# Attention probability transposes regrouped into 64-row halves across paired PSUM banks

A Trainium2 kernel in Tile, reviewed for correctness before it was run.

## The reference

~~~python
import jax
import jax.numpy as jnp
from jax import lax
import numpy as np
D_MODEL = 1024
BATCH = 1
SEQ = 256
DEPTH = 2
CTX_LEN = 256
GRID_W = 64
CONV_DIM = 512
CONV_K = 31
NA_HEADS = 8
HEAD_DIM = 64
NA_DIM = NA_HEADS * HEAD_DIM
NA_KH_MAX = 8
NA_KW = 16
ROPE_THETA = 10000.0
FFN_DIM = 2816
FFN_CONV_K = 3
N_BRANCH = 2
EPS = 1e-6
GLU_END = 2 * CONV_DIM
QKV_END = GLU_END + 3 * NA_DIM
IN_DIM = QKV_END + N_BRANCH * D_MODEL
kernel_name = "hybrid_conformer_natten_dit_trunk"
def rmsnorm(x, g):
    xf = x.astype(jnp.float32)
    y = xf * lax.rsqrt(jnp.mean(xf * xf, axis=-1, keepdims=True) + EPS)
    return (y * g.astype(jnp.float32)).astype(x.dtype)
def layernorm(x, g, b):
    xf = x.astype(jnp.float32)
    mu = jnp.mean(xf, axis=-1, keepdims=True)
    var = jnp.mean(jnp.square(xf - mu), axis=-1, keepdims=True)
    y = (xf - mu) * lax.rsqrt(var + EPS)
    return (y * g.astype(jnp.float32) + b.astype(jnp.float32)).astype(x.dtype)
def modulate(h, shift, scale):
    return h * (1 + scale) + shift
def dwconv1d(x, w, b):
    k, ch = w.shape
    y = lax.conv_general_dilated(
        x, w.astype(x.dtype)[:, None, :], window_strides=(1,),
        padding=[(k // 2, k // 2)],
        dimension_numbers=("NWC", "WIO", "NWC"),
        feature_group_count=ch)
    return y + b
def split_heads(t):
    b, l, _ = t.shape
    return t.reshape(b, l, NA_HEADS, HEAD_DIM).transpose(0, 2, 1, 3)
def merge_heads(t):
    b, h, l, d = t.shape
    return t.transpose(0, 2, 1, 3).reshape(b, l, h * d)
def rope_2d(x, pos_row, pos_col):
    half = HEAD_DIM // 2
    inv_freq = ROPE_THETA ** (-jnp.arange(0, half, 2, dtype=jnp.float32) / half)
    def rot(xa, pos):
        ang = pos[:, None] * inv_freq[None, :]
        cos, sin = jnp.cos(ang), jnp.sin(ang)
        x1, x2 = jnp.split(xa.astype(jnp.float32), 2, axis=-1)
        return jnp.concatenate([x1 * cos - x2 * sin, x1 * sin + x2 * cos], axis=-1)
    out = jnp.concatenate([rot(x[..., :half], pos_row), rot(x[..., half:], pos_col)], axis=-1)
    return out.astype(x.dtype)
def conv_branch(p_glu, dw, dw_b, ln_g, ln_b, w_o):
    a, g = jnp.split(p_glu, 2, axis=-1)
    u = a * jax.nn.sigmoid(g)
    u = dwconv1d(u, dw, dw_b)
    u = jax.nn.silu(layernorm(u, ln_g, ln_b))
    return u @ w_o
def neighbourhood_attention(q, k, v, k_ctx, v_ctx, rpb):
    b, h, l, dh = q.shape
    rows = l // GRID_W
    kh = min(NA_KH_MAX, rows)
    n_win = kh * NA_KW
    qg = q.reshape(b, h, rows, GRID_W, dh)
    kg = k.reshape(b, h, rows, GRID_W, dh)
    vg = v.reshape(b, h, rows, GRID_W, dh)
    cols = jnp.arange(GRID_W)
    col_start = jnp.clip(cols - NA_KW // 2, 0, GRID_W - NA_KW)
    col_idx = col_start[:, None] + jnp.arange(NA_KW)[None, :]
    dc_idx = col_idx - cols[:, None] + (NA_KW - 1)
    scale = HEAD_DIM ** -0.5
    def row_block(r):
        row_start = jnp.clip(r - kh // 2, 0, rows - kh)
        q_r = lax.dynamic_index_in_dim(qg, r, axis=2, keepdims=False)
        k_band = lax.dynamic_slice_in_dim(kg, row_start, kh, axis=2)
        v_band = lax.dynamic_slice_in_dim(vg, row_start, kh, axis=2)
        k_win = k_band[:, :, :, col_idx]
        v_win = v_band[:, :, :, col_idx]
        s_win = jnp.einsum("bhqd,bhiqjd->bhqij", q_r, k_win,
                           preferred_element_type=jnp.float32) * scale
        dr_idx = row_start + jnp.arange(kh) - r + (NA_KH_MAX - 1)
        bias = rpb[:, dr_idx[None, :, None], dc_idx[:, None, :]]
        s_win = s_win + bias[None].astype(jnp.float32)
        s_ctx = jnp.einsum("bhqd,bhcd->bhqc", q_r, k_ctx,
                           preferred_element_type=jnp.float32) * scale
        s = jnp.concatenate([s_win.reshape(b, h, GRID_W, n_win), s_ctx], axis=-1)
        p = jax.nn.softmax(s, axis=-1).astype(v.dtype)
        p_win = p[..., :n_win].reshape(b, h, GRID_W, kh, NA_KW)
        p_ctx = p[..., n_win:]
        return (jnp.einsum("bhqij,bhiqjd->bhqd", p_win, v_win)
                + jnp.einsum("bhqc,bhcd->bhqd", p_ctx, v_ctx))
    out = lax.map(row_block, jnp.arange(rows))
    return out.transpose(1, 2, 0, 3, 4).reshape(b, h, l, dh)
def context_attention(q, k, v):
    s = jnp.einsum("bhqd,bhkd->bhqk", q, k, preferred_element_type=jnp.float32) * (HEAD_DIM ** -0.5)
    p = jax.nn.softmax(s, axis=-1).astype(v.dtype)
    return jnp.einsum("bhqk,bhkd->bhqd", p, v)
def gated_merge(p_gate, y_conv, y_attn, w_o):
    g_conv, g_attn = jnp.split(jax.nn.sigmoid(p_gate), 2, axis=-1)
    return (g_conv * y_conv + g_attn * y_attn) @ w_o
def conv_ffn(h, w_up, dw, dw_b, w_down):
    u = dwconv1d(h @ w_up, dw, dw_b)
    a, g = jnp.split(u, 2, axis=-1)
    return (jax.nn.silu(g) * a) @ w_down
def setup_inputs(seed: int = 0) -> dict:
    key = jax.random.key(seed)
    ks = jax.random.split(key, 24)
    n = jax.random.normal
    f32 = jnp.float32
    D = D_MODEL
    return {
        "x": n(ks[0], (BATCH, SEQ, D), f32),
        "c": n(ks[1], (BATCH, D), f32),
        "ctx": n(ks[2], (BATCH, CTX_LEN, D), f32),
        "c_ctx": n(ks[3], (D,), f32),
        "w_ada": n(ks[4], (DEPTH, D, 6 * D), f32) * (0.5 * D ** -0.5),
        "b_ada": n(ks[5], (DEPTH, 6 * D), f32) * 0.02,
        "norm1_g": 1.0 + 0.02 * n(ks[6], (DEPTH, D), f32),
        "w_in": n(ks[7], (DEPTH, D, IN_DIM), f32) * D ** -0.5,
        "conv_dw": n(ks[8], (DEPTH, CONV_K, CONV_DIM), f32) * CONV_K ** -0.5,
        "conv_dw_b": n(ks[9], (DEPTH, CONV_DIM), f32) * 0.02,
        "conv_ln_g": 1.0 + 0.02 * n(ks[10], (DEPTH, CONV_DIM), f32),
        "conv_ln_b": n(ks[11], (DEPTH, CONV_DIM), f32) * 0.02,
        "w_conv_out": n(ks[12], (DEPTH, CONV_DIM, D), f32) * CONV_DIM ** -0.5,
        "na_rpb": n(ks[13], (DEPTH, NA_HEADS, 2 * NA_KH_MAX - 1, 2 * NA_KW - 1), f32) * 0.1,
        "w_na_out": n(ks[14], (DEPTH, NA_DIM, D), f32) * NA_DIM ** -0.5,
        "w_out": n(ks[15], (DEPTH, D, D), f32) * D ** -0.5,
        "norm2_g": 1.0 + 0.02 * n(ks[16], (DEPTH, D), f32),
        "w_up": n(ks[17], (DEPTH, D, 2 * FFN_DIM), f32) * D ** -0.5,
        "ffn_dw": n(ks[18], (DEPTH, FFN_CONV_K, 2 * FFN_DIM), f32) * FFN_CONV_K ** -0.5,
        "ffn_dw_b": n(ks[19], (DEPTH, 2 * FFN_DIM), f32) * 0.02,
        "w_down": n(ks[20], (DEPTH, FFN_DIM, D), f32) * FFN_DIM ** -0.5,
        "final_norm_g": 1.0 + 0.02 * n(ks[21], (D,), f32),
    }
def reference(x, c, ctx, c_ctx, w_ada, b_ada, norm1_g, w_in, conv_dw, conv_dw_b, conv_ln_g,
              conv_ln_b, w_conv_out, na_rpb, w_na_out, w_out, norm2_g, w_up, ffn_dw, ffn_dw_b,
              w_down, final_norm_g):
    L = x.shape[1]
    t = jnp.arange(L)
    pos_row = (t // GRID_W).astype(jnp.float32)
    pos_col = (t % GRID_W).astype(jnp.float32)
    xc = ctx
    s_lat = jax.nn.silu(c)
    s_ctx = jax.nn.silu(c_ctx)
    for l in range(DEPTH):
        last = l == DEPTH - 1
        mod = (s_lat @ w_ada[l] + b_ada[l])[:, None, :]
        sh1, sc1, g1, sh2, sc2, g2 = jnp.split(mod, 6, axis=-1)
        mod_c = s_ctx @ w_ada[l] + b_ada[l]
        csh1, csc1, cg1, csh2, csc2, cg2 = jnp.split(mod_c, 6, axis=-1)
        h = modulate(rmsnorm(x, norm1_g[l]), sh1, sc1)
        hc = modulate(rmsnorm(xc, norm1_g[l]), csh1, csc1)
        p = h @ w_in[l]
        if last:
            kv_c = hc @ w_in[l][:, GLU_END + NA_DIM:QKV_END]
            k_c, v_c = (split_heads(u) for u in jnp.split(kv_c, 2, axis=-1))
        else:
            pc = hc @ w_in[l]
            q_c, k_c, v_c = (split_heads(u) for u in jnp.split(pc[..., GLU_END:QKV_END], 3, axis=-1))
        q, k, v = (split_heads(u) for u in jnp.split(p[..., GLU_END:QKV_END], 3, axis=-1))
        q = rope_2d(q, pos_row, pos_col)
        k = rope_2d(k, pos_row, pos_col)
        y_conv = conv_branch(p[..., :GLU_END], conv_dw[l], conv_dw_b[l], conv_ln_g[l],
                             conv_ln_b[l], w_conv_out[l])
        y_attn = merge_heads(neighbourhood_attention(q, k, v, k_c, v_c, na_rpb[l])) @ w_na_out[l]
        x = x + g1 * gated_merge(p[..., QKV_END:], y_conv, y_attn, w_out[l])
        h2 = modulate(rmsnorm(x, norm2_g[l]), sh2, sc2)
        x = x + g2 * conv_ffn(h2, w_up[l], ffn_dw[l], ffn_dw_b[l], w_down[l])
        if not last:
            yc_conv = conv_branch(pc[..., :GLU_END], conv_dw[l], conv_dw_b[l], conv_ln_g[l],
                                  conv_ln_b[l], w_conv_out[l])
            yc_attn = merge_heads(context_attention(q_c, k_c, v_c)) @ w_na_out[l]
            xc = xc + cg1 * gated_merge(pc[..., QKV_END:], yc_conv, yc_attn, w_out[l])
            hc2 = modulate(rmsnorm(xc, norm2_g[l]), csh2, csc2)
            xc = xc + cg2 * conv_ffn(hc2, w_up[l], ffn_dw[l], ffn_dw_b[l], w_down[l])
    return rmsnorm(x, final_norm_g)
_drawn_inputs = setup_inputs
def setup_inputs(seed=0):
    import zlib
    import numpy as np
    out = dict(_drawn_inputs(seed))
    spreads = {}
    factors = {'norm1_g': 8.0,
     'conv_dw_b': 8.0,
     'conv_ln_g': 8.0,
     'conv_ln_b': 8.0,
     'na_rpb': 8.0,
     'norm2_g': 6.84,
     'ffn_dw_b': 7.105,
     'final_norm_g': 2.748}
    for name, (base, spread) in spreads.items():
        noise = np.random.default_rng([zlib.crc32(name.encode()), seed]).standard_normal(out[name].shape)
        drawn = base * np.exp(spread * noise) if base else spread * noise
        out[name] = jnp.asarray(drawn.astype(out[name].dtype))
    for name, factor in factors.items():
        out[name] = (out[name] * factor).astype(out[name].dtype)
    return out
~~~

## The kernel before

This version passed the check below.

Parts that the change does not touch are left out, as marked.

~~~python
from contextlib import ExitStack
import concourse.bass as bass
import concourse.tile as tile
from concourse import mybir
from concourse._compat import with_exitstack
from concourse.masks import make_identity
F32 = mybir.dt.float32
F32R = mybir.dt.float32r
BF16 = mybir.dt.bfloat16
AF = mybir.ActivationFunctionType
ALU = mybir.AluOpType
AX = mybir.AxisListType
P = 128
D = 1024
KD = D // P
DEPTH = 2
S = 256
GW = 64
HEADS = 8
HD = 64
CONV = 512
KC = CONV // P
TAPS = 31
PAD = TAPS // 2
FFN = 2816
KF = FFN // P
EPS = 1e-6
MASKED = -1.0e30
UW = 1024
LAT, CTX = slice(0, S), slice(S, 2 * S)
BADA, N1G, DW, DWB, LNG, LNB, N2G, FDW, FDB, NPAR = 0, 48, 56, 180, 184, 188, 192, 200, 332, 376
U_GLU0, U_V, U_IN, U_NA, U_CO, U_WO, U_UP, U_DN = 0, 2, 6, 36, 40, 44, 52, 96
NU = 118
T_GLU, T_Q, T_K, T_GATE = 0, 6, 10, 14
SWAP16 = [(i + 16) % 32 for i in range(32)]
@with_exitstack
def trunk(ctx: ExitStack, tc: tile.TileContext, xt, cvec, crow, wall, wada, params, bias_t, rope_t, out):
    nc = tc.nc
    pe, act, dve, pool, sp = nc.tensor, nc.scalar, nc.vector, nc.gpsimd, nc.sync
    PS = bass.MemoryType.PSUM
    cp = ctx.enter_context(tc.tile_pool(name="const", bufs=1))
    xp = ctx.enter_context(tc.tile_pool(name="x", bufs=1))
    wp = ctx.enter_context(tc.tile_pool(name="w", bufs=1))
    hp = ctx.enter_context(tc.tile_pool(name="h", bufs=1))
    tp = ctx.enter_context(tc.tile_pool(name="tmp", bufs=1))
    psp = ctx.enter_context(tc.tile_pool(name="ps", bufs=1, space=PS))
# ... lines 47 to 50 left out
    BANKS = {"main": 4, "sc": 2, "pt": 1, "po": 1}
    def psum(tag="main"):
        return psp.tile([P, 512], F32, tag=tag, bufs=BANKS[tag], name=nm(tag))
    def tmp(w=512):
        return tp.tile([P, w], F32, tag="t", bufs=5, name=nm("t"))
    def small(shape, tag, bufs=2):
        return tp.tile(shape, F32, tag=tag, bufs=bufs, name=nm(tag))
    def sl(w, i):
        return w[:, i * P : (i + 1) * P]
    side = []
# ... lines 61 to 80 left out
    ea0 = start.enter_context(tc.tile_pool(name="ea0", bufs=1))
    cv = cp.tile([P, KD, 2], F32, name="cv")
    act.dma_start(cv, cvec)
    par = cp.tile([P, DEPTH * NPAR + KD], F32, name="par")
    act.dma_start(par[:, :DW], params[:, :DW])
    ident = cp.tile([P, P], F32, name="ident")
    make_identity(nc, ident)
    one = cp.tile([P, 1], F32, name="one")
    dve.memset(one, 1.0)
    act.activation(small([P, 1], "wb", 4), one, AF.Silu)
    mhalf = cp.tile([P, 4], F32, name="mhalf")
    dve.memset(mhalf, -0.5)
    sil = ea0.tile([P, 2 * KD + 32], F32, name="sil")
    dve.memset(sil, 0.0)
    act.activation(sil[:, : 2 * KD], cv.rearrange("p k s -> p (k s)"), AF.Silu)
    warm = psum("sc")
    def busy(n):
        for _ in range(n):
            mm = pe.matmul(sl(warm, 0), ident, ident, start=True, stop=True)
        return mm
    queue = [busy(14)]
# ... lines 102 to 107 left out
    def raw_unit(src, r=None):
        r = wp.tile([P, UW], F32, tag="raw", bufs=4, name=nm("raw")) if r is None else r
        lastdma[0] = sp.dma_start(r, src)
        return r
    def wparts(l, u, at=None, cuts=2):
        r = wp.tile([P, UW], F32, tag="raw", bufs=4, name=nm("raw"))
        hi = (at or wp).tile([P, UW], F32R, tag="whi", bufs=4, name=nm("whi"))
        lo = (at or wp).tile([P, UW], F32R, tag="wlo", bufs=4, name=nm("wlo"))
# ... lines 116 to 118 left out
        def split(c):
            act.copy(hi[:, c], r[:, c])
            dve.tensor_tensor(lo[:, c], r[:, c], hi[:, c].bitcast(F32), ALU.subtract)
        def more():
# ... lines 123 to 130 left out
    def cols(w, i):
        return sl(w[0], i), sl(w[1], i)
    def mm3(ps, w, xh, xl, start, stop):
        pe.matmul(ps, w[0], xh, start=start, stop=False)
        pe.matmul(ps, w[0], xl, start=False, stop=False)
        pe.matmul(ps, w[1], xh, start=False, stop=stop)
    def group(ps, ws, xh, xl, c):
        n = len(ws)
# ... lines 139 to 147 left out
    mods = [cp.tile([P, 6 * KD, 2], F32, name=f"mod{l}") for l in range(DEPTH)]
    def ada_half(ps, u, r):
        for g in range(4):
            mm = pe.matmul(
                ps[32 * g : 32 * g + 32, :S], sil[:, 8 * u + 2 * g : 8 * u + 2 * g + 32], r[:, g * S : (g + 1) * S],
                start=u == 0, stop=u == 1,
            )
        return mm
    def ada_products(l, j, bank, place=lambda: None):
        ps = psum(bank)
        for u in range(2):
            ada_half(ps, u, raw_unit(wada[l, 2 * j + u], place()))
        return ps
    lastev = [None]
    def ada_rows(ps):
        ev = tmp()[:, :S]
        lastev[0] = act.copy(ev, ps[:, :S])
        return ev
    def ada_sums(l, j, ev):
        n = slice(j, j + 9, 8) if l == 0 and j < 8 else slice(2 * j, 2 * j + 2)
        pt = psum("pt")
        for i in range(2):
            mm = pe.transpose(sl(pt, i), sl(ev, i), ident)
        m = mods[l][:, n, :]
        dve.tensor_reduce(m, pt[:, :S].rearrange("p (i g s) -> p i s g", i=2, g=4)[:, :, 0:2, :], AX.X, ALU.add)
        b = par[:, l * NPAR + BADA : l * NPAR + BADA + 6 * KD][:, n].unsqueeze(2).to_broadcast([P, 2, 2])
        dve.tensor_tensor(m, m, b, ALU.add)
# ... lines 175 to 183 left out
    def across(pool_, s, **kw):
        t = pool_.tile([P, D], F32, name=nm("sb"), **kw)
# ... lines 186 to 190 left out
    def ada_dots(l, tiles, sb, place=lambda: None):
        left = 0
        for n in tiles:
# ... lines 194 to 197 left out
            r = raw_unit(wada[l, n], place())
            for s, v in enumerate(sb):
                dve.tensor_tensor_reduce(
                    tmp().bitcast(BF16), r, v, 1.0, pr(l, BADA + n, 1), ALU.mult, ALU.add, mods[l][:, n, s : s + 1]
# ... lines 202 to 212 left out
    def gain(l, part, off, k, ns=2):
        if (l, part) not in gains:
            gains[l, part] = cp.tile([P, KD, 2], F32, name=f"gain{l}_{part}")
# ... lines 216 to 218 left out
    x = [xp.tile([P, 2 * S], F32, name=f"x{k}") for k in range(KD)]
    class SumSq:
# ... lines 221 to 224 left out
        def add(self, src, last=False):
            T = self.T
            if self.n == 0:
                act.activation(self.acc[:, :T], src, AF.Square)
            elif last and T == S and self.apart:
                q = tmp()[:, :T]
                dve.tensor_tensor(q, src, src, ALU.mult)
                self.parts.append(q)
            else:
                q = tmp()[:, :T]
                act.activation(q, src, AF.Square)
                if last and self.apart:
                    self.parts.append(q)
# ... lines 238 to 240 left out
    def sum_squares(n, T, apart=False):
        at = tp.tile([P, 512], F32, tag="ss", name=nm("ss"))
        return [SumSq(T, at[:, i * T : (i + 1) * T], apart) for i in range(n)]
    def rstd(ss, n, bank):
        nt = ss.T // P
        pt = psum("pt")
        for i, p in enumerate(ss.parts):
            for t in range(nt):
                pe.matmul(
                    pt[:, t : t + 1], sl(p, t), one, start=i == 0 and t == 0, stop=i == len(ss.parts) - 1,
                    skip_group_check=True,
                )
        return (yield from root(pt, nt, n, bank))
    def root(pt, nt, n, bank):
        red = small([P, nt], "red")
        mid = dve.tensor_scalar(red, pt[:, :nt], 1.0 / n, EPS, ALU.mult, ALU.add)
        rs = small([P, nt], "rs")
        pool.tensor_tensor(rs, red, mhalf[:, :nt], ALU.pow)
        yield mid
        yield
        pb = psum(bank)
        for t in range(nt):
            pe.transpose(sl(pb, t), rs[:, t : t + 1].to_broadcast([P, P]), ident)
        return pb
    def h_tiles():
        return [[hp.tile([P, 2 * S + 2], F32R, tag=f"h{i}{k}", name=nm("h")) for k in range(KD)] for i in range(2)]
# ... lines 267 to 272 left out
            a, b = gains[l, scale][:, k, s : s + 1], mod(l, shift, k, s)
            dve.scalar_tensor_tensor(y[:, c], x[k][:, c], a, pb[:, o : o + S], ALU.mult, ALU.mult)
            high = act.activation(hi[:, c], y[:, c], AF.Identity, bias=b)
            low = dve.scalar_tensor_tensor(lo[:, c], y[:, c], b, hi[:, c].bitcast(F32), ALU.add, ALU.subtract)
        return high, low
    def norm(l, acc, scale, shift, goff, h, streams, rest=0):
        for _ in range(rest):
            yield
        pb = yield from rstd(acc, D, "po")
        for k in range(KD):
            if streams[0] == 0:
                gain(l, scale, goff, k, 1 if l == DEPTH - 1 and scale == 4 else 2)
        for k in range(KD):
            modulated(l, pb, scale, shift, k, h, streams)
            if k % 2:
                yield
    HALF = [slice(0, HD), slice(HD, P)]
    class Attention:
        def __init__(self, l, eb, T, V, oh, ol):
            self.l, self.eb, self.T, self.V, self.oh, self.ol = l, eb, T, V, oh, ol
            self.todo, self.soft, self.pv, self.n, self.at = [], [], [], 0, 0
            self.ctx, self.pairs, self.last = [], 0, None
        def pair(self, j, q, k, bt, last):
            self.pairs, self.last = self.pairs + 1, last
            self.todo.append((self.n, LAT, [(j, qt, q, k, bt) for qt in range(2)]))
            if self.T > S:
                self.ctx.append((j, None, q, k, None))
                if len(self.ctx) == 2:
                    self.todo.append((self.n, CTX, self.ctx))
                    self.ctx = []
        def busy(self):
            return self.todo or self.soft or self.pv
        def ahead(self, j):
            while any(it[0] <= j for _, _, its in self.todo for it in its):
                self.step(True)
        def run(self):
            while True:
                self.step()
                yield
        def step(self, now=False):
            self.n += 1
            since = self.n - self.at
            if not now and (since < (4 if self.todo else 3 if self.soft else 2) or not self.todo and self.pairs < 4):
                return
            if self.todo and not now and self.n - self.todo[0][0] < 2:
                return
            self.at = self.n
            pv, self.pv = self.pv, []
            soft, self.soft = self.soft, []
            for what, its, pps in soft:
                with tc.issue_after(self.last.ins), tc.issue_after(self.done.ins):
                    self.turn(what, its, pps)
            for work in pv:
                self.values(*work, "sc" if work[0] == CTX and not (soft or self.todo) else "po")
            if self.todo:
                _, what, its = self.todo.pop(0)
                outs = [self.products(it, [psum(t) for t in tags]) for it, tags in zip(its, (("sc", "sc"), ("pt", "main")))]
                self.soft.append((what, its, [(self.scores if what == LAT else self.ctx_scores)(it, o) for it, o in zip(its, outs)]))
        def product(self, out, q, k, c, d):
            for n, (a, b) in enumerate(((0, 0), (0, 1), (1, 0))):
                for o, r in zip(out, HALF):
                    pe.matmul(o, q[r, a, c], k[r, b, d], start=n == 0, stop=n == 2)
        def products(self, it, out):
            j, qt, q, k, bt = it
            if qt is not None:
                self.product(out, q, k, slice(qt * P, (qt + 1) * P), slice(0, 2 * S))
            else:
                for t in range(2):
                    self.product([ps[:, t * S : (t + 1) * S] for ps in out], q, k, slice(S + t * P, S + (t + 1) * P), CTX)
            return out
        def scores(self, it, out):
            qt, bt = it[1], it[-1]
            pps = []
            for i, ps in enumerate(out):
                mx = small([P, 1], "mx")
                p2, b2 = ps.rearrange("p (a k) -> p a k", a=2), bt[:, 2 * qt + i :: 4 - 2 * qt - i, :]
                dve.tensor_tensor_reduce(p2, p2, b2, -1.0, 3.0e38, ALU.add, ALU.min, mx)
                pp = self.eb.tile([P, 512], F32, tag="pp", bufs=4, name=nm("pp"))
                sm = small([P, 1], "sm")
                self.exp = act.activation(pp, ps, AF.Exp, bias=mx, scale=-1.0, accum_out=sm)
                ri = small([P, 1], "ri")
                dve.reciprocal(ri, sm)
                self.done = act.mul(pp, pp, ri)
                pps.append(pp)
            return pps
        def ctx_scores(self, it, out):
            pps = []
            for ps in out:
                mx = small([P, 2], "mx2")
                dve.tensor_reduce(mx, ps.rearrange("p (q k) -> p q k", q=2), AX.X, ALU.max, negate=True)
                pp = self.eb.tile([P, 512], F32, tag="pp", bufs=4, name=nm("pp"))
                sm = small([P, 2], "sm2")
                for t in range(2):
                    c = slice(t * S, (t + 1) * S)
                    self.exp = act.activation(pp[:, c], ps[:, c], AF.Exp, bias=mx[:, t : t + 1], accum_out=sm[:, t : t + 1])
                ri = small([P, 2], "ri2")
                dve.reciprocal(ri, sm)
                for t in range(2):
                    c = slice(t * S, (t + 1) * S)
                    self.done = act.mul(pp[:, c], pp[:, c], ri[:, t : t + 1])
                pps.append(pp)
            return pps
        def turn(self, what, its, pps):
            pts = [self.eb.tile([P, 4, S], F32, tag="pT", bufs=4, name=nm("pT")) for _ in range(2)]
            for n, tags in enumerate((("sc", "sc"), ("pt", "main"))):
                for i, pp in enumerate(pps[n]):
                    pt = psum(tags[i])
                    if what == LAT:
                        for kt in range(4):
                            pe.transpose(sl(pt, kt), sl(pp, kt), ident)
                        act.copy(pts[i][:, :, n * P : (n + 1) * P], pt.rearrange("p (k q) -> p k q", k=4))
                    else:
                        for t in range(2):
                            for kt in range(2):
                                pe.transpose(pt[:, kt * S + t * P : kt * S + (t + 1) * P], sl(pp, 2 * t + kt), ident)
                        act.copy(pts[i][:, 2 * n : 2 * n + 2, :], pt.rearrange("p (k q) -> p k q", k=2))
            js = [its[0][0]] if what == LAT else [it[0] for it in its]
            self.pv.append((what, js, pts))
        def values(self, what, js, pts, bank):
            po = psum(bank)
            kts = range(4) if what == LAT else range(2, 4)
            for n, j in enumerate(js):
                c = slice(n * S, (n + 1) * S)
                for kt in kts:
                    for i in range(2):
                        h = 2 * j + i
                        pe.matmul(
                            po[i * HD : (i + 1) * HD, c], self.V[kt][:, h * HD : (h + 1) * HD],
                            pts[i][:, 2 * n + kt - kts[0], :], start=kt == kts[0], stop=kt == kts[-1],
                        )
            for n, j in enumerate(js):
                c = slice(n * S, (n + 1) * S)
                act.copy(self.oh[j][:, what], po[:, c])
                dve.tensor_tensor(self.ol[j][:, what], po[:, c], self.oh[j][:, what].bitcast(F32), ALU.subtract)
    sums0 = psum("pt")
    def sum0(q, first, last):
        for t in range(4):
            mm = pe.matmul(sums0[:, t : t + 1], sl(q, t), one, start=first and t == 0, stop=last, skip_group_check=True)
        return mm
    ada0 = psum("po")
    for k in range(KD):
        sp.dma_start(x[k], xt[k])
        q = tmp()
        if k < KD - 1:
            act.activation(q, x[k], AF.Square)
        else:
            act.activation(q[:, LAT], x[k][:, LAT], AF.Square)
            dve.tensor_tensor(q[:, CTX], x[k][:, CTX], x[k][:, CTX], ALU.mult)
        if k >= KD - 2:
            queued(sum0, q, False, k == KD - 1)
        elif k % 2:
            dve.tensor_tensor(q, q, prev, ALU.add)
            queued(sum0, q, k == 1, False)
            queued(busy, 3)
        prev = q
        if k >= KD - 3 and k != KD - 2:
            ra = raw_unit(wada[0, k // (KD - 1)])
            if k < KD - 1:
                queued(ada_half, ada0, 0, ra)
    queued(ada_half, ada0, 1, ra)
    h1 = h_tiles()
    for l in range(DEPTH):
        last = l == DEPTH - 1
        NS = 1 if last else 2
        T = NS * S
        ALL = slice(0, T)
        with ExitStack() if last else start as e1a:
            ea = e1a.enter_context(tc.tile_pool(name=f"ea{l}", bufs=1)) if last else ea0
            cb = [ea.tile([P, NS, S], F32, name=f"cb{l}_{j}") for j in range(KC)]
            oh = [ea.tile([P, T], F32R, name=f"oh{l}_{j}") for j in range(4)]
            ol = [ea.tile([P, T], F32R, name=f"ol{l}_{j}") for j in range(4)]
            rope = ea.tile([P, 2, S], F32, name=f"rope{l}")
            NU_ = KC if last else 2
            us = [ea.tile([P, NS, S + 2 * PAD], F32, name=f"u{l}_{i}") for i in range(NU_)]
            for u in us:
                pool.memset(u, 0.0)
            gates = []
            def new_gate(pool_, n):
                g = pool_.tile([P, T], F32, name=f"g{l}_{n}")
                gates.append(g)
                return g
            taps = []
            def conv_tap(j, t):
                w = par[:, l * NPAR + DW + j * TAPS + t : l * NPAR + DW + j * TAPS + t + 1]
                src = us[j % NU_][:, :, t : t + S]
                if t == 0:
                    dve.tensor_scalar(cb[j], src, w, pr(l, DWB + j, 1), ALU.mult, ALU.add)
                else:
                    dve.scalar_tensor_tensor(cb[j], src, w, cb[j], ALU.mult, ALU.add)
            rate = [0]
            def conv_run():
                while True:
                    for _ in range(rate[0]):
                        if taps:
                            conv_tap(*taps.pop(0))
                    yield
            def glu(j, pa, pg):
                while taps and taps[0][0] <= j - NU_:
                    conv_tap(*taps.pop(0))
                sg = tmp()
                act.activation(sg[:, :T], pg[:, :T], AF.Sigmoid)
                dve.tensor_tensor(
                    us[j % NU_][:, :, PAD : PAD + S],
                    pa[:, :T].rearrange("p (s t) -> p s t", s=NS),
                    sg[:, :T].rearrange("p (s t) -> p s t", s=NS), ALU.mult,
                )
                taps.extend((j, t) for t in range(TAPS))
            def in_group(t, c, tag="main"):
                return group(psum(tag), unit8(l, U_IN + t), *h1, c)
            def glu_groups(j):
                pa = in_group(T_GLU + 2 * (j - 1), ALL)
                pg = in_group(T_GLU + 2 * (j - 1) + 1, ALL)
                glu(j, pa, pg)
            raw_gates = []
            def gate(pool_, n, raw=True):
                ps = in_group(T_GATE + n, ALL)
                g = new_gate(pool_, n)
                if raw:
                    act.copy(g, ps[:, :T])
                    raw_gates.append(g)
                else:
                    act.activation(g, ps[:, :T], AF.Sigmoid)
            with ExitStack() as e1b:
                eb = e1b.enter_context(tc.tile_pool(name=f"eb{l}", bufs=1))
                V = [eb.tile([P, CONV], F32, name=f"V{l}_{t}") for t in range(4)]
                att = Attention(l, eb, T, V, oh, ol)
                def v_tile(pv, w, k, toks, parts=range(3)):
                    i = k % 2
                    for t in toks:
                        c = slice(t * P, (t + 1) * P)
                        b = slice(i * 512, (i + 1) * 512)
                        for n in parts:
                            pe.matmul(
                                pv[t], h1[n == 1][k][:, c], w[n == 2][:, b], start=k + n == 0, stop=k == KD - 1 and n == 2
                            )
                if l == 0:
                    pv = [psum() for _ in range(4)]
                    places = [0]
                    def place():
                        places[0] += 1
                        if places[0] % 2:
                            return eb.tile([P, UW], F32, tag="q", bufs=2, name=nm("raw"))
                        return eb.tile([P, UW], F32, tag="k", bufs=2, name=nm("raw"))
# ... lines 516 to 518 left out
                    rv = wp.tile([P, UW], F32, tag="raw", bufs=4, name=nm("raw"))
                    wv = [wp.tile([P, UW], F32R, tag=t, bufs=4, name=nm(t)) for t in ("whi", "wlo")]
# ... lines 521 to 524 left out
                    wg = [wp.tile([P, UW], F32R, tag=t, bufs=4, name=nm(t)) for t in ("whi", "wlo")]
                    with tc.issue_after(lastev[0].ins):
                        act.copy(wv[0][:, cuts[0]], rv[:, cuts[0]])
                    def low_part(w, r, c):
                        dve.tensor_tensor(w[1][:, c], r[:, c], w[0][:, c].bitcast(F32), ALU.subtract)
                    def more():
                        act.copy(wg[0][:, cuts[0]], rg[:, cuts[0]])
                        act.copy(pb, ps)
                        act.copy(wv[0][:, cuts[1]], rv[:, cuts[1]])
                        act.copy(wg[0][:, cuts[1]], rg[:, cuts[1]])
                        for w, r, c in ((wv, rv, cuts[0]), (wg, rg, cuts[0]), (wv, rv, cuts[1])):
                            low_part(w, r, c)
# ... lines 537 to 542 left out
                    pb = tp.tile([P, 512], F32, tag="ss", name="rstd0")
                    pg0 = [psum("sc") for _ in range(2)]
                    wgs = {0: wg}
                    parts0 = [(k, i) for k in range(KD) for i in range(2)]
# ... lines 547 to 581 left out
                else:
                    sp.dma_start(rope, rope_t)
                    pg0 = [psum("sc") for _ in range(2)]
                    for uu in range(2):
                        wg = wunit(l, U_GLU0 + uu)
# ... lines 587 to 596 left out
                def qk(j):
                    att.ahead(j - 2)
                    bt = eb.tile([P, 5, S], F32, tag="bias", bufs=2 if last else 1, name=nm("bias"))
                    both = []
                    for what in range(2):
                        w = T if what == 0 else 2 * S
                        sc = HD ** -0.5 if what == 0 else 1.0
                        ps = in_group((T_Q, T_K)[what] + j, slice(0, w))
                        if what == 0:
                            with tc.issue_after(lastdma[0].ins):
                                sp.dma_start(bt, bias_t[l, j])
                        r1, r2 = tmp(), tmp()
                        dve.tensor_tensor(r1[:, LAT], ps[:, LAT], rope[:, 0, :], ALU.mult)
                        dve.stream_shuffle(r2[:, LAT], ps[:, LAT], SWAP16)
                        dve.tensor_tensor(r2[:, LAT], r2[:, LAT], rope[:, 1, :], ALU.mult)
                        dve.tensor_tensor(r1[:, LAT], r1[:, LAT], r2[:, LAT], ALU.add)
                        f = eb.tile([P, 2, w], F32R, tag="qk"[what], bufs=2, name=nm("qk"))
                        for src, c in ((r1, LAT), (ps, CTX))[: w // S]:
                            act.activation(f[:, 0, c], src[:, c], AF.Identity, scale=sc)
                            end = dve.scalar_tensor_tensor(
                                f[:, 1, c], src[:, c], sc, f[:, 0, c].bitcast(F32), ALU.mult, ALU.subtract
                            )
                        both.append(f)
                    att.pair(j, *both, bt, end)
                if l == 0:
                    for t in range(4):
                        act.copy(V[t], pv[t])
                    qk(0)
                    arun = att.run()
# ... lines 626 to 629 left out
                else:
                    wvs = [wunit(l, U_V + uu) for uu in range(4)]
                    for half in range(2):
                        pv = {t: psum() for t in (2 * half, 2 * half + 1)}
                        for k in range(KD):
                            v_tile(pv, wvs[k // 2], k, pv)
                            if k % 2:
                                slot()
                        for t, p in pv.items():
                            act.copy(V[t], p)
                    glu_groups(2)
                    rate[0] = 3
# ... lines 642 to 660 left out
            with ExitStack() as e1c:
                ec = e1c.enter_context(tc.tile_pool(name=f"ec{l}", bufs=1))
# ... lines 663 to 670 left out
                sh_ = [ec.tile([P, T], F32R, name=f"sh{l}_{j}") for j in range(KC)]
                sl_ = [ec.tile([P, T], F32R, name=f"sl{l}_{j}") for j in range(KC)]
                def layer_norm():
# ... lines 674 to 680 left out
                    sm = tp.tile([P, 512], F32, tag="ss", name=nm("ss"))
# ... lines 682 to 684 left out
                    yield
                    pm = psum("po")
                    pe.matmul(pm[:, :T], one.to_broadcast([P, P]), sm[:, :T], start=True, stop=True)
                    (s2,) = sum_squares(1, T)
                    for j in range(KC):
# ... lines 690 to 694 left out
                    for j in range(KC):
# ... lines 696 to 699 left out
                        dve.scalar_tensor_tensor(flat[j], flat[j], b, sg[:, :T], ALU.add, ALU.mult)
                        act.copy(sh_[j], flat[j])
                        dve.tensor_tensor(sl_[j], flat[j], sh_[j].bitcast(F32), ALU.subtract)
                        yield
# ... lines 704 to 713 left out
                def branch(base, xh, xl):
                    for n in range(0, KD, 2):
                        w = wunit(l, base + n // 2)
                        for i in range(2):
                            yield n + i, group(psum(), [cols(w, 4 * i + k) for k in range(KC)], xh, xl, ALL)
                for n, pa in branch(U_NA, oh, ol):
                    dve.tensor_tensor(gates[KD + n], pa[:, :T], gates[KD + n], ALU.mult)
                finish(ln)
                pace[0] = 0.0
                for n, pc in branch(U_CO, sh_, sl_):
                    t = tmp()[:, :T]
                    dve.tensor_tensor(t, pc[:, :T], gates[n], ALU.mult)
                    dve.tensor_tensor(t, t, gates[KD + n], ALU.add)
                    act.copy(z[0][n][:, :T], t)
                    dve.tensor_tensor(z[1][n][:, :T], t, z[0][n][:, :T].bitcast(F32), ALU.subtract)
                def residual(ss_, ps, part, n, s, off):
# ... lines 730 to 733 left out
                RAW = slice(S, 2 * S + 2)
                def plain(k):
                    hi, lo = z[0][k][:, CTX], z[1][k][:, CTX]
                    g = gains[l, 4][:, k, 0:1]
                    lastev[0] = act.activation(hi, x[k][:, LAT], AF.Identity, scale=g)
                    dve.scalar_tensor_tensor(lo, x[k][:, LAT], g, hi.bitcast(F32), ALU.mult, ALU.subtract)
                def plain_shift(k):
                    hi, lo = (z[i][k][:, 2 * S : 2 * S + 2] for i in range(2))
                    b = mod(l, 3, k, 0).to_broadcast([P, 2])
                    act.copy(hi, b)
                    dve.tensor_tensor(lo, b, hi.bitcast(F32), ALU.subtract)
                if not last:
# ... lines 746 to 751 left out
                NB = KD if last else KD // 2
                for n in range(NB):
                    ps = group(psum(), unit8(l, U_WO + n), *z, ALL)
                    for s in range(NS):
                        residual(sss[s], ps, 2, n, s, s * S)
# ... lines 757 to 762 left out
                for s in range(NS if held else 0):
                    for n, w in zip(range(NB, KD), held):
                        c = slice(s * S, (s + 1) * S)
                        ps = psum()
                        for k in range(KD):
                            mm3(ps[:, c], w[k], z[0][k][:, c], z[1][k][:, c], k == 0, k == KD - 1)
# ... lines 769 to 775 left out
        with ExitStack() as e2:
            ef = e2.enter_context(tc.tile_pool(name=f"ef{l}", bufs=1))
# ... lines 778 to 796 left out
            def ffn_out(i, pa, pg):
# ... lines 798 to 805 left out
                if i < KF - 1 or last:
                    a = ef.tile([P, T], F32R, name=f"fh{l}_{i}")
                    b = ef.tile([P, T], F32R, name=f"fl{l}_{i}")
                else:
                    ab = ef.tile([P, 2 * T], F32R, tag="late", name=f"fhl{l}_{i}")
                    a, b = ab[:, :T], ab[:, T:]
                lastev[0] = act.copy(a, ca_)
                dve.tensor_tensor(b, ca_, a.bitcast(F32), ALU.subtract)
                fh[i], fl[i] = a, b
            ups = [U_UP + t for i in range(KF) for t in (i, KF + i)]
            first = [unit8(l, u, ef if last else None) for u in ups[:4]]
            pss = [psum("sc"), psum("sc"), psum(), psum()]
            if last:
                with tc.issue_after(lastev[0].ins):
                    act.activation(small([P, 1], "mx"), one, AF.Silu)
                for k in range(KD):
                    for w, ps in zip(first, pss):
                        mm3(ps[:, : S + 2], w[k], h2[0][k][:, RAW], h2[1][k][:, RAW], k == 0, k == KD - 1)
                    if k == 2:
# ... lines 825 to 829 left out
                rb = ef.tile([P, 512], F32, name="rstd1")
                act.copy(rb[:, LAT], pb[:, LAT])
                for i, ps in enumerate(pss):
                    b = small([P, 1], "wb", 4)
                    act.copy(b, ps[:, S : S + 1])
                    u = ef.tile([P, S], F32, name=f"u{l}_{i}")
                    dve.tensor_tensor(u, ps[:, LAT], rb[:, LAT], ALU.mult)
                    act.activation(u, u, AF.Identity, bias=b)
                    pss[i] = u
            else:
                for k in range(KD):
                    for w, ps in zip(first, pss):
                        mm3(ps[:, LAT], w[k], h2[0][k][:, LAT], h2[1][k][:, LAT], k == 0, k == KD - 1)
                    slot()
                finish(nl)
            for i in range(2):
                if not last:
                    for k in range(KD):
                        for w, ps in zip(first[2 * i : 2 * i + 2], pss[2 * i : 2 * i + 2]):
                            mm3(ps[:, CTX], w[k], h2[0][k][:, CTX], h2[1][k][:, CTX], k == 0, k == KD - 1)
                if not last:
# ... lines 851 to 862 left out
            for i in range(2, KF):
                w = [unit8(l, ups[2 * i + t]) for t in range(2)]
                pa, pg = (group(psum(), w_, *h2, ALL) for w_ in w)
                ffn_out(i, pa, pg)
                if last and i in (3, 4):
# ... lines 868 to 874 left out
            NB = 0 if last else KD - 2
            if not last:
                pace[0] = 0.55
            else:
                pace[0] = 0.3
                row = lambda: ef.tile([P, UW], F32, tag="row", bufs=2, name=nm("row"))
                add_side(ada_dots(1, range(40, 48), [across(ef, 0)], row))
            for streams, ns in [((0, 1), range(NB)), *(((s,), range(NB, KD)) for s in range(NS))]:
                wu = None
                c = slice(streams[0] * S, (streams[-1] + 1) * S)
                for n in ns:
                    ps = psum()
                    for k in range(KF):
                        t = n * KF + k
# ... lines 889 to 895 left out
                    if last:
                        scaled = act.mul(x[n][:, CTX], x[n][:, LAT], par[:, DEPTH * NPAR + n : DEPTH * NPAR + n + 1])
                        if n == KD - 2:
                            with tc.issue_after(scaled.ins):
# ... lines 900 to 905 left out
            if last:
                std, rs = small([P, 2], "red"), small([P, 2], "rs")
                pt = psum("pt")
                for i, p in enumerate(sss[0].parts):
                    for t in range(2):
                        pe.matmul(
                            pt[:, t : t + 1], sl(p, t), one, start=i == 0 and t == 0, stop=i == len(sss[0].parts) - 1,
                            skip_group_check=True,
                        )
                act.activation(std, pt[:, 0:2], AF.Sqrt, bias=eps, scale=1.0 / D)
                dve.reciprocal(rs, std)
                pb = psum("po")
                for t in range(2):
                    pe.transpose(sl(pb, t), rs[:, t : t + 1].to_broadcast([P, P]), ident)
                for k in range(0, KD, 2):
                    y = tmp()
                    for i in range(2):
                        c = slice(i * S, (i + 1) * S)
                        dve.tensor_tensor(y[:, c], x[k + i][:, CTX], pb[:, LAT], ALU.mult)
                        if k == 0:
                            sp.dma_start(out[0][:, c], y[:, c])
# ... lines 927 to 942 left out
def _ada_units(w):
    import numpy as np
    u = np.ascontiguousarray(w.transpose(0, 2, 1)).reshape(DEPTH, 48, P, UW).copy()
    u[0, :16] = w[0][:, : 2 * D].reshape(2, 4, P, 2, 8, P).transpose(4, 0, 2, 1, 3, 5).reshape(16, P, UW)
    u[0, 16:26] = w[0].reshape(2, 4, P, 24, S).transpose(3, 0, 2, 1, 4)[8:13].reshape(10, P, UW)
# ... lines 948 to 972 left out
def kernel(**inputs):
# ... lines 974 to 1005 left out
    args = [
        nc.dram_tensor(f"in_{n}", v.shape, mybir.dt.from_np(v.dtype), kind="ExternalInput").ap()
        for n, v in arrays.items()
    ]
    out = nc.dram_tensor("out_0", (KD // 2, P, 2 * S), F32, kind="ExternalOutput").ap()
# ... lines 1011 to 1013 left out
    got = r.results[0]["out_0"]
    return np.ascontiguousarray(got.reshape(KD // 2, P, 2, S).transpose(0, 2, 1, 3).reshape(D, S).T).reshape(1, S, D).astype(f32, copy=False)
~~~

## The change

The change speeds up turning the softmax probabilities before the value product. Each 128x128 transpose becomes two transposes of 64 rows, which use the upper or the lower half of the PE array. The two heads of a pair are interleaved, so each two transposes of one pass, one per head, sit on different row halves and write different PSUM banks and can overlap. Each head's bank is then copied to its `pT` tile as before.

~~~diff
--- before.py
+++ after.py
@@ -374,19 +374,19 @@
             return pps
         def turn(self, what, its, pps):
             pts = [self.eb.tile([P, 4, S], F32, tag="pT", bufs=4, name=nm("pT")) for _ in range(2)]
             for n, tags in enumerate((("sc", "sc"), ("pt", "main"))):
-                for i, pp in enumerate(pps[n]):
-                    pt = psum(tags[i])
+                outs = [psum(t) for t in tags]
+                for src in range(4):
+                    o = src * P if what == LAT else src % 2 * S + src // 2 * P
+                    for halves in (HALF, HALF[::-1]):
+                        for pt, pp, r in zip(outs, pps[n], halves):
+                            pe.transpose(pt[:, o + r.start : o + r.stop], sl(pp, src)[r], ident[r, r])
+                for pt, pT in zip(outs, pts):
                     if what == LAT:
-                        for kt in range(4):
-                            pe.transpose(sl(pt, kt), sl(pp, kt), ident)
-                        act.copy(pts[i][:, :, n * P : (n + 1) * P], pt.rearrange("p (k q) -> p k q", k=4))
+                        act.copy(pT[:, :, n * P : (n + 1) * P], pt.rearrange("p (k q) -> p k q", k=4))
                     else:
-                        for t in range(2):
-                            for kt in range(2):
-                                pe.transpose(pt[:, kt * S + t * P : kt * S + (t + 1) * P], sl(pp, 2 * t + kt), ident)
-                        act.copy(pts[i][:, 2 * n : 2 * n + 2, :], pt.rearrange("p (k q) -> p k q", k=2))
+                        act.copy(pT[:, 2 * n : 2 * n + 2, :], pt.rearrange("p (k q) -> p k q", k=2))
             js = [its[0][0]] if what == LAT else [it[0] for it in its]
             self.pv.append((what, js, pts))
         def values(self, what, js, pts, bank):
             po = psum(bank)
~~~

## The check

The check is the build for the chip, then a run in the instruction-level simulator with its race detector on. The run must end, and the outputs must be finite and agree with the reference within bounds. The ways it can end:

A. it passes
B. a data race: two accesses to the same memory (SBUF, PSUM or DRAM) that nothing orders, a PSUM bank conflict among them
C. a semaphore race: a wait that different increments can meet, or an increment or clear that is not ordered with a wait and can change what the wait sees
D. deadlock or hang: instructions wait on each other for ever, whether the build finds the cycle, the simulator stops, or the run times out
E. NaN or inf turns up in an output or on the way
F. wrong values: finite, but they differ from the reference by more than the check allows
G. a read of memory that was never written or still holds another tile's data, or an access out of bounds
H. the build refuses the kernel: no space, an operand or instruction that the hardware rules do not allow, or a check of the builder such as low-precision accumulation
I. the chip stops the program with an error

## The review, before the run

**Index map.** `in_` is `sl(pp, src)[r]`, 64 partitions by 128 columns, and `ident[r, r]` is a 64x64 identity starting on the same partition, 0 or 64. The result is 128x64 and goes to `pt[:, o + r.start : o + r.stop]`.
- For `LAT`, `o = src * P`, which equals the old `sl(pt, kt)`.
- For `CTX`, the old code put source block `2*t+kt` at `kt*S + t*P`. With `src = 2t+kt`, `src % 2 * S + src // 2 * P` gives 0, 256, 128, 384 for src 0..3, the same as before.
- Per bank, 4 sources x 2 halves x 64 columns = 512 columns, so the full-width `act.copy` reads no unwritten byte.
- `pp` is fully written by `act.mul` or by its two half-width writes.

**Operand rules.** Data and identity share their start partition, and all operands are F32. A 64-row, 128-column tile position is already used by `product` (`q[r, a, c]`, `k[r, b, d]`). A transpose at partition 64 is new here, but it needs no shape or alignment that the matmul lacks. `[r]` on an access pattern is a plain partition slice.

**Written-bits.** Several transposes per bank were already in use. Nothing accumulates, so bits cleared by one transpose cannot spoil another. A transpose only moves values, so splitting it costs no precision.

**PSUM row tiles (least trust).** The Trainium skill's PSUM page says that different row tiles must not write one bank x quadrant at the same time. Each bank now receives both row halves, whereas `product` ties one half to one bank. With banks A and B, the emitted order is:
- T1 rows 0→A, T2 rows 64→B
- T3 rows 64→A, T4 rows 0→B
- T5 rows 0→A, T6 rows 64→B

T3 shares its rows with T2, so it follows T2, which was issued after the equally long T1. T5 follows T4 on the same rows, and T4 was issued after T3. T6 comes after T5, which follows T4. Every pair that can overlap is therefore on different banks, which is what `HALF[::-1]` buys.

The remaining doubt is reordering. T2 needs head 1's `pp`, which is finished later than head 0's. If the scheduler found T2 unready, it could place T3 directly after T1, on different rows of the same bank. `step` normally waits three slots before a turn, but `ahead` forces steps with `now=True`. Even then the writes are disjoint columns issued by one in-order engine, so there is no byte-level race. Only a row-tile collision check would object.

**PE to ACT.** Each copy depends on the last transpose into its own bank. The TensorE page of the Trainium skill says matmuls complete in program order, even across row tiles, so waiting on the last write covers the earlier ones. While bank A is being copied, PE may still write B, which is a different bank.

**Slots.** `outs = [psum(t) for t in tags]` needs two `sc` together, then one `pt` and one `main`. `BANKS` has 2, 1 and 4. `products` already asks for the same pairs at once.
- - The previous holders of the `sc` and `pt` slots are the score tiles, and their exps precede the turn in the code.
- The `issue_after(self.done.ins)` edges place the ACT copies after earlier `act.mul`s, which do not depend on the turn. No cycle forms.
- `rstd` reads its `pt` tile before the first yield, and `turn` itself has no yield.
- `pT` keeps four slots: two being written and two waiting for `values`. Their first-write order is unchanged.
- `pp` keeps four slots, and all four are consumed by the turn before the next scores need new ones.

**Semaphores.** None are written by hand; the framework derives them. `values` reads `pts` with the layout it had before.

Chances: A 0.70, B 0.11, C 0.01, D 0.04, E 0.01, F 0.03, G 0.01, H 0.07, I 0.02.

Forecast: A

## The result

The version failed with a data race.

~~~text
PsumBankConflict: PSUM bank conflict (core 0): PE WRITE(sc_169_1016) and the earlier PE WRITE(sc_169_1016) both use PSUM bank 0, partitions 0-31, and nothing orders them: the earlier instruction is PE instruction #460 and engine PE is only synchronized with PE instructions through #386. PSUM collision: two Tensor Engine matmuls from different row tiles (stationary operands at SBUF partitions 0 and 64, tiling mode 64x128) write the same PSUM bank quadrant (partitions 0-127 and 0-127) without ordering. The PE array runs different row tiles of one tiling mode concurrently; on trn2 this is NRT error 1004 (PSUM_COLLISION) at 4 or more fp32 columns per matmul and silently wrong sums at 1-2 columns. Order the two with a semaphore wait, or put them on different banks. (neuron-cc's scheduler fences such pairs, in a pass concourse does not run; Tile serializes the accesses to each PSUM bank.)
Prior Instruction I-1018 :  PE Matmult wait:S[Activation_49]>=67 out=[dt.float32@sc_169_1016_set:[[512, 128], [1, 64]]] in=[dt.float32@ident_80_set:[[128, 64], [1, 64]], dt.float32@pp_132_852_set:[[512, 64], [1, 128]]] start_tensor_calc=True stop_tensor_calc=True is_transpose=True tile_size=(64, 128) tile_position=(0, 0) 
Current Instruction I-1020 :  PE Matmult out=[dt.float32@sc_169_1016_set+64:[[512, 128], [1, 64]]] in=[dt.float32@ident_80_set+8256:[[128, 64], [1, 64]], dt.float32@pp_132_852_set+32768:[[512, 64], [1, 128]]] start_tensor_calc=True stop_tensor_calc=True is_transpose=True tile_size=(64, 128) tile_position=(64, 0) 
~~~

## The repair

A later version passed the same check. Against the failing version:

~~~diff
--- before.py
+++ after.py
@@ -367,44 +367,45 @@
                     self.exp = act.activation(pp[:, c], ps[:, c], AF.Exp, bias=mx[:, t : t + 1], accum_out=sm[:, t : t + 1])
                 ri = small([P, 2], "ri2")
                 dve.reciprocal(ri, sm)
                 for t in range(2):
                     c = slice(t * S, (t + 1) * S)
                     self.done = act.mul(pp[:, c], pp[:, c], ri[:, t : t + 1])
                 pps.append(pp)
             return pps
         def turn(self, what, its, pps):
-            pts = [self.eb.tile([P, 4, S], F32, tag="pT", bufs=4, name=nm("pT")) for _ in range(2)]
+            pT = self.eb.tile([P, 2, 4, S], F32, tag="pT", bufs=2, name=nm("pT"))
             for n, tags in enumerate((("sc", "sc"), ("pt", "main"))):
-                outs = [psum(t) for t in tags]
-                for src in range(4):
-                    o = src * P if what == LAT else src % 2 * S + src // 2 * P
-                    for halves in (HALF, HALF[::-1]):
-                        for pt, pp, r in zip(outs, pps[n], halves):
-                            pe.transpose(pt[:, o + r.start : o + r.stop], sl(pp, src)[r], ident[r, r])
-                for pt, pT in zip(outs, pts):
+                outs = [psum(t).rearrange("p (i s q) -> p i s q", i=2, s=4) for t in tags]
+                for i, pp in enumerate(pps[n]):
+                    for s in range(4):
+                        src = s if what == LAT else s % 2 * 2 + s // 2
+                        for pt, r in zip(outs, HALF):
+                            pe.transpose(pt[:, i, s], sl(pp, src)[r], ident[r, r])
+                for pt, r in zip(outs, HALF):
                     if what == LAT:
-                        act.copy(pT[:, :, n * P : (n + 1) * P], pt.rearrange("p (k q) -> p k q", k=4))
+                        act.copy(pT[:, :, :, n * P + r.start : n * P + r.stop], pt)
                     else:
-                        act.copy(pT[:, 2 * n : 2 * n + 2, :], pt.rearrange("p (k q) -> p k q", k=2))
+                        to = pT[:, :, 2 * n : 2 * n + 2].rearrange("p i k (t q) -> p i (k t) q", t=2)
+                        act.copy(to[:, :, :, r], pt)
             js = [its[0][0]] if what == LAT else [it[0] for it in its]
-            self.pv.append((what, js, pts))
-        def values(self, what, js, pts, bank):
+            self.pv.append((what, js, pT))
+        def values(self, what, js, pT, bank):
             po = psum(bank)
             kts = range(4) if what == LAT else range(2, 4)
             for n, j in enumerate(js):
                 c = slice(n * S, (n + 1) * S)
                 for kt in kts:
                     for i in range(2):
                         h = 2 * j + i
                         pe.matmul(
                             po[i * HD : (i + 1) * HD, c], self.V[kt][:, h * HD : (h + 1) * HD],
-                            pts[i][:, 2 * n + kt - kts[0], :], start=kt == kts[0], stop=kt == kts[-1],
+                            pT[:, i, 2 * n + kt - kts[0]], start=kt == kts[0], stop=kt == kts[-1],
                         )
             for n, j in enumerate(js):
                 c = slice(n * S, (n + 1) * S)
                 act.copy(self.oh[j][:, what], po[:, c])
                 dve.tensor_tensor(self.ol[j][:, what], po[:, c], self.oh[j][:, what].bitcast(F32), ALU.subtract)
     sums0 = psum("pt")
     def sum0(q, first, last):
         for t in range(4):
             mm = pe.matmul(sums0[:, t : t + 1], sl(q, t), one, start=first and t == 0, stop=last, skip_group_check=True)
~~~

## Why

The changed loop sends both row halves of one `pp` into the same PSUM bank. These lines cause it:

`for halves in (HALF, HALF[::-1]):`
`pe.transpose(pt[:, o + r.start : o + r.stop], sl(pp, src)[r], ident[r, r])`

On the first pass `outs[0]` receives rows 0-63 of `pps[n][0]` and `outs[1]` receives rows 64-127 of `pps[n][1]`. On the reversed pass `outs[0]` receives rows 64-127 and `outs[1]` rows 0-63. Each bank is thus written from row tiles 0 and 64 for each of the four values of `src`.

The two printed instructions are the two writes to `outs[0]` for `n` = 0, `src` = 0.
- The tag is `sc`, which only `n` = 0 gives to `outs[0]`.
- I-1018, the earlier of the two, writes offset 0 from `tile_position=(0, 0)`; on `outs[1]` the code writes that half second.
- I-1020 writes offset +64 from `tile_position=(64, 0)`. Its `pp` offset is 32768 = 64 * 512, and its `ident` offset is 8256 = 64 * 128 + 64.
- Offset 0 fits `LAT` and `CTX` alike, so the message does not say which kind of turn it was.

The outputs are disjoint columns, but both cover partitions 0-127 of bank 0. The detector compares bank and quadrant, not bytes. I-1020 prints no wait, and PE was synchronised with its own instructions only through #386, while the earlier write is #460. The detector does not count program order on PE as an order between writes of different row tiles of one tiling mode to one bank and quadrant. The message's remark that the framework serialises accesses to each PSUM bank does not hold for this pair: no wait appears on it.

The repair changes which bank a row half goes to. `for pt, r in zip(outs, HALF):` binds `outs[0]` to rows 0-63 and `outs[1]` to rows 64-127 for both heads and all four blocks. A bank now holds `i=2, s=4` blocks of 64 columns, 512 in all, from a single row tile. Consecutive transposes alternate row halves, on different banks. This cures the fault, because no two row tiles share a bank inside a turn; the diff writes no wait by hand.

The remaining edits follow from the new layout. A bank now holds both heads for half of the queries, so the two `pT` tiles become one `[P, 2, 4, S]` tile. With `bufs=2` that is the same space as four half-size slots. `src = s if what == LAT else s % 2 * 2 + s // 2`, the two copies and `pT[:, i, ...]` in `values` keep the index map. They do not order the transposes of one bank among themselves.

Two things stay open. The log does not show what ran between I-1018 and I-1020. It also does not show whether the two writes would overlap in time, since in code order the `outs[1]` transpose on rows 64-127 stands between them.

## On a chip

Harm is possible: the Trainium skill's PSUM page reports that two TensorE writes from different row tiles of one tiling mode into one bank and quadrant raise error 1004 at four or more fp32 columns, and leaves the synchronisation to software; here each write has 64 columns. Whether these two writes would really overlap, with a transpose on the second one's rows between them in code order, is shown by nothing here, and no chip run is shown.

## The review in hindsight

The review found the right place, called it the least trusted, stated the bank rule and even wrote "Only a row-tile collision check would object". It then forecast A and gave B 0.11.

The step that went wrong is "T3 shares its rows with T2, so it follows T2, which was issued after the equally long T1", followed by "Every pair that can overlap is therefore on different banks". That is a timing argument running through a third instruction. The rule asks for synchronisation or separate banks, and the check includes a race detector whose message asks for a semaphore wait or different banks for such a pair. Nothing in the loop supplies a wait between transposes of one bank. The review limited its doubt to reordering, although no wait orders T1 and T3 in the emitted order either.

"which is what `HALF[::-1]` buys" leaves out the cost: the reversed pass is what brings the second row half onto each bank. The code held the contrast, and the review quoted it: `product` ties one half to one bank, through `for o, r in zip(out, HALF):`, and that code had already passed. A list of (bank, row half) pairs per `src` would have shown (A,0), (B,64), (A,64), (B,0) before any run.

Its index map, slot counts and operand checks are not contradicted by the log.

## What to carry to other kernels

When matmuls or transposes are split into row tiles, list for each PSUM bank and quadrant every row tile that writes it with no semaphore wait or explicit drain ordering those writes. More than one of one tiling mode is a conflict even when the columns are disjoint. Bind each row half to its own bank, and let the evacuating copy restore the layout. Do not count program order on TensorE, or equal instruction lengths, as an ordering between row tiles of one tiling mode that write one bank and quadrant.
